# A change to a kernel

A Trainium2 kernel in Tile. Each change is traced through the code before it is run; then its result is given, and at the end why.

## The inputs

From the reference program:

~~~python
D_MODEL = 1024
BATCH = 1
SEQ = 1024
DEPTH = 1
DEC_BATCH = 8
DEC_SEQ = 4
PAST_LEN = 8192
PAGE_SIZE = 128
N_META = 16
CHUNK = 64
BR_WIDTH = 512
N_BRANCH = 4
GLA_HEADS = 4
GLA_DK = 64
GLA_DV = BR_WIDTH // GLA_HEADS
GLA_LOWRANK = 16
GLA_GATE_NORM = 16.0
HG_HEADS = 4
HG_EXPAND = BR_WIDTH // HG_HEADS
HG_DV = BR_WIDTH // HG_HEADS
ML_HEADS = 4
ML_DH = BR_WIDTH // ML_HEADS
CONV_WIDTH = 31
CONV_CH = BR_WIDTH
EPS = 1e-6
LB_FLOOR = 1e-30
IN_SPLITS = (
    GLA_HEADS * GLA_DK, GLA_HEADS * GLA_DK, BR_WIDTH, GLA_LOWRANK, BR_WIDTH,
    HG_HEADS * HG_EXPAND, HG_HEADS * HG_EXPAND, HG_HEADS * HG_DV, BR_WIDTH,
    BR_WIDTH, BR_WIDTH, BR_WIDTH, ML_HEADS, ML_HEADS, BR_WIDTH, BR_WIDTH,
    CONV_CH, CONV_CH, BR_WIDTH,
    N_BRANCH * D_MODEL,
)
D_IN = sum(IN_SPLITS)
kernel_name = "hybrid_gla_hgrn2_mlstm_conformer_step"
_first_inputs = setup_inputs
_narrow_inputs = setup_inputs
~~~

The reference program's inputs, by name, type and shape:

~~~text
x_prompt: float32 [1, 1024, 1024]
x_sample: float32 [8, 4, 1024]
state_gla: float32 [1, 8, 4, 64, 128]
state_hgrn: float32 [1, 8, 4, 128, 128]
state_mlstm_C: float32 [1, 8, 4, 128, 128]
state_mlstm_n: float32 [1, 8, 4, 128]
state_mlstm_m: float32 [1, 8, 4]
state_conv: float32 [1, 8, 30, 512]
meta_tokens: float32 [16, 1024]
norm_w: float32 [1, 1024]
w_in: float32 [1, 1024, 11800]
gla_wgk2: float32 [1, 16, 256]
gla_bgk: float32 [1, 256]
gla_norm: float32 [1, 128]
hg_lb_logits: float32 [1, 512]
hg_norm: float32 [1, 128]
ml_bi: float32 [1, 4]
ml_bf: float32 [1, 4]
ml_norm: float32 [1, 512]
conv_w: float32 [1, 31, 512]
conv_b: float32 [1, 512]
conv_ln_g: float32 [1, 512]
conv_ln_b: float32 [1, 512]
w_branch: float32 [1, 4, 512, 1024]
w_out: float32 [1, 1024, 1024]
final_norm: float32 [1024]
~~~

## The kernel

This version passes the check below. Parts that the changes do not touch are left out, as marked.

~~~python
from contextlib import ExitStack
import numpy as np
import concourse.bass as bass
import concourse.tile as tile
import concourse.bacc as bacc
from concourse import mybir
from concourse.bass_utils import run_bass_kernel_spmd as _run
from concourse._compat import with_exitstack
from concourse.masks import make_identity
F32 = mybir.dt.float32
F32R = mybir.dt.float32r
I32 = mybir.dt.int32
U8 = mybir.dt.uint8
AF = mybir.ActivationFunctionType
ALU = mybir.AluOpType
AX = mybir.AxisListType
PSUM = bass.MemoryType.PSUM
DRAM = bass.MemoryType.DRAM
NM, NPR, NSEQ, NDEC = 16, 1024, 8, 4
NP = NM + NPR
NT = NP + NSEQ * NDEC
NY = NT - NM
D = 1024
P = 128
EPS = 1e-6
BIG = 1.0e30
KD = D // P
OFF = {}
# ... lines 29 to 35 left out
DIN = _o
GA = [(0, 358), (358, 358), (716, 356)]
GY = [(16, 352), (368, 352), (720, 352)]
HT = NT // 2
HS = HT // 2
KH = KD // 2
NDIR = 4
LEVELS = [1, 2, 4, 8, 16, 32, 64]
TAIL = NT - NPR
PK = {}
# ... lines 46 to 50 left out
NPK = _o
def _level_span(h):
    return NT if h <= 2 else (NP if h <= 8 else NPR)
@with_exitstack
def trunk(ctx, tc, hx, w_in, w_sm, w_br, w_out, pk, wgk2, mlb, fnorm, s_gla, s_hg, s_c, s_n, s_m, s_cv,
# ... lines 56 to 58 left out
    V, S, G, T, DMA = nc.vector, nc.scalar, nc.gpsimd, nc.tensor, nc.sync
    cst = ctx.enter_context(tc.tile_pool(name="cst", bufs=1))
    dr = ctx.enter_context(tc.tile_pool(name="dr", bufs=1, space=DRAM))
    pools, opened = {}, {}
    def open_pool(name, **kw):
        opened[name] = tc.tile_pool(name=name, reuse_waits="tile", **kw)
        pools[name] = opened[name].__enter__()
        return pools[name]
    def close_pools(*names):
        for n in names:
            opened.pop(n).__exit__(None, None, None)
    def acc_tile(name="acc"):
        return pools["pa"].tile([P, 512], F32, name=name, tag="acc")
# ... lines 72 to 74 left out
    def const(name, shape, src, dt=F32):
        t = cst.tile(shape, dt, name=name, tag=name)
        DMA.dma_start(t, src)
        return t
    S.preload_act_table_set("natural_log_exp_and_others")
    ident = cst.tile([P, P], F32, name="ident", tag="ident")
    make_identity(nc, ident)
    ones = cst.tile([P, 1], F32, name="ones", tag="ones")
    G.memset(ones, 1.0)
    onesb = cst.tile([P, 2], F32, name="onesb", tag="onesb")
# ... lines 85 to 87 left out
    mhalf = cst.tile([P, 1], F32, name="mhalf", tag="mhalf")
    G.memset(mhalf, -0.5)
    pkt = const("pkt", [P, NPK], pk)
    def col(name, i=0):
        return pkt[:, PK[name][0] + i:PK[name][0] + i + 1]
    def mmt(name):
        return pools["pm"].tile([P, 512], F32, name=name, tag="mm")
    def rsqrt(v, r0=0):
        G.tensor_tensor(v, v, mhalf[r0:r0 + v.shape[0], 0:1].broadcast_to(list(v.shape)), ALU.pow)
        return v
    zscr = dr.tile([16, P, NY], F32, name="zscr", tag="zscr")
    rscr = dr.tile([16, NT], F32, name="rscr", tag="rscr")
    fscr = dr.tile([2, P, NT], F32, name="fscr", tag="fscr")
    gscr = dr.tile([32, P, NY], F32, name="gscr", tag="gscr")
    cscr = dr.tile([4, P, NY], F32, name="cscr", tag="cscr")
    xscr = dr.tile([2, P, KH, HT], F32, name="xscr", tag="xscr")
    sscr = dr.tile([16, P, NY], F32, name="sscr", tag="sscr")
    yscr = dr.tile([4, P, NY], F32, name="yscr", tag="yscr")
    def load_raw(src, c0, kd=KD):
        raw = pools["wp"].tile([P, KD, P], F32, name="wraw", tag="wraw")
        src = src if c0 is None else src[:, c0:c0 + P].rearrange("(k p) m -> p k m", p=P)
        DMA.dma_start(raw[:, :kd], src)
        return raw
    def split_w(raw, kd=KD, E=None, pool="wp"):
        hi = pools[pool].tile([P, KD, P], F32R, name="wh", tag="wh", bufs=2)
        lo = pools[pool].tile([P, KD, P], F32R, name="wl", tag="wl", bufs=2)
        S.activation(hi[:, :kd], raw[:, :kd], AF.Copy)
        (E or G).tensor_tensor(lo[:, :kd], raw[:, :kd], hi[:, :kd], ALU.subtract)
        return hi, lo
    def load_w(src, c0, kd=KD):
        return split_w(load_raw(src, c0, kd), kd)
    xp = open_pool("xp", bufs=1, side="right")
    xh = xp.tile([P, KD, NT], F32R, name="xh", tag="xh")
    xl = xp.tile([P, KD, NT], F32R, name="xl", tag="xl")
    with tc.tile_pool(name="x0", bufs=9, side="right", reuse_waits="tile") as x0:
        hs = []
        def load_h(i):
            n = min(P, NT - i * P)
            h = x0.tile([P, D], F32, name="h", tag="h")
            DMA.dma_start(h[:n], hx[i * P:i * P + n, :])
            hs.append((h, n))
        for i0 in (0, 3, 6):
            for i in range(i0, i0 + 3):
                load_h(i)
                h, n = hs[i]
                ss = x0.tile([P, 1], F32, name="ss", tag="ss", bufs=9)
                sq = x0.tile([P, D], F32, name="sq", tag="sq", bufs=1)
# ... lines 135 to 152 left out
    def mm3(ps, wh, wl, ah, al, kd, order=None):
        for i, k in enumerate(order or range(kd)):
            T.matmul(ps, wh(k), ah(k), start=(i == 0), stop=False)
            T.matmul(ps, wh(k), al(k), start=False, stop=False)
            T.matmul(ps, wl(k), ah(k), start=False, stop=(i == kd - 1))
    def proj_w(hi, lo, groups, evac):
        for t0, n in groups:
            ps = acc_tile()
            mm3(ps[:, :n], lambda k: hi[:, k, :], lambda k: lo[:, k, :],
                lambda k: xh[:, k, t0:t0 + n], lambda k: xl[:, k, t0:t0 + n], KD)
            evac(ps[:, :n], t0, n)
    def proj(sec, i, groups, evac):
        hi, lo = load_w(w_in, OFF[sec] + i * P)
        proj_w(hi, lo, groups, evac)
    xs = {}
    UW = 30 + NP
    STB = {"p1": 2, "u2": 2, "p5": 1, "u3": 2, "g11": 2, "sg": 2}
    def gtl(tag, shape, bufs=1, name=None, dt=F32):
        return pools["gph"].tile(shape, dt, name=name or tag, tag=tag, bufs=bufs)
    def stt(tag, name=None):
        return gtl(tag, [P, HT], STB[tag], name)
    def gate_direct(j, late=None, w=None, tmp=None):
        def ev(ps, t0, n):
            if late is not None:
                S.activation(late[:, t0 - NM:t0 - NM + n], ps, AF.Sigmoid)
                return
            g = (tmp() if tmp else stt("g11", "gd"))[:, :n]
            S.activation(g, ps, AF.Sigmoid)
            DMA.dma_start(gscr[j, :, t0 - NM:t0 - NM + n], g)
        proj_w(*(w or load_w(w_in, OFF["gate"] + j * P)), GY, ev)
    def combine_x():
        pool = open_pool("xs", bufs=1, side="right")
        sh = pool.tile([P, 3, KH, HT], F32R, name="sh", tag="sh")
        sl = pool.tile([P, 3, KH, HT], F32R, name="sl", tag="sl")
        for i, t in enumerate((xh, xl)):
            DMA.dma_start(xscr[i], t[:, 0:KH, HT:].bitcast(F32))
        s1 = [gtl("u", [P, 2, HT], name="s1a"), gtl("y", [P, 2, HT], name="s1b")]
        def put(dh, dl, r):
            S.activation(dh, r, AF.Copy)
            V.tensor_tensor(dl, r, dh, ALU.subtract)
        for k in range(KH):
# ... lines 194 to 201 left out
            for i, r in enumerate((r11, r21, r12)):
                put(sh[:, i, k], sl[:, i, k], r)
        for k in range(KH):
            put(xh[:, k, HT:], xl[:, k, HT:], s1[k // 2][:, k % 2])
        a = lambda k0, t0: (xh[:, k0:k0 + KH, t0:t0 + HT], xl[:, k0:k0 + KH, t0:t0 + HT])
        xs.update(a11=a(0, 0), a12=a(KH, 0), a22=a(KH, HT), s1=a(0, HT), s2=(sh[:, 0], sl[:, 0]),
                  s3=(sh[:, 1], sl[:, 1]), s4=(sh[:, 2], sl[:, 2]))
    def pair(c0, c1, c11, c12, c22, c21):
        wp = pools["gph"]
        r0, r1 = load_raw(w_in, c0), load_raw(w_in, c1)
        b11, b21, b12, b22 = r0[:, :KH], r0[:, KH:], r1[:, :KH], r1[:, KH:]
        w1 = split_w(r0)
        ta = wp.tile([P, KD, P], F32, name="ta", tag="tt", bufs=2)
# ... lines 215 to 218 left out
        tb = wp.tile([P, KD, P], F32, name="tb", tag="tt", bufs=2)
# ... lines 220 to 224 left out
        ps = lambda tag: [pools["ps"].tile([P, 512], F32, name="s" + tag, tag="a" if tag == "a" else "r",
                                           bufs=2 if tag == "a" else 5)[:, :HS] for _ in range(2)]
        def prod(w, o, x, s, out, start, stop):
            xa, xb = (t[:, :, s * HS:(s + 1) * HS] for t in xs[x])
            for k in range(KH):
                wh, wl = w[0][:, o + k], w[1][:, o + k]
                T.matmul(out, wh, xa[:, k], start=start and k == 0, stop=False, skip_group_check=True)
                T.matmul(out, wh, xb[:, k], start=False, stop=False, skip_group_check=True)
                T.matmul(out, wl, xa[:, k], start=False, stop=stop and k == KH - 1, skip_group_check=True)
        h = lambda t, s: t[:, s * HS:(s + 1) * HS]
        a, b, c = ps("a"), ps("b"), ps("c")
        p1, u2 = stt("p1"), stt("u2")
        for s in range(2):
            prod(w1, 0, "a11", s, a[s], True, True)
            S.activation(h(p1, s), a[s], AF.Copy)
        for s in range(2):
            prod(w2, KH, "s2", s, b[s], True, True)
            V.tensor_tensor(h(u2, s), h(p1, s), b[s], ALU.add)
        p5, u3 = stt("p5"), stt("u3")
        for s in range(2):
            prod(w2, 0, "s1", s, c[s], True, True)
            S.activation(h(p5, s), c[s], AF.Copy)
        for s in range(2):
            prod(w1, KH, "a12", s, a[s], False, True)
            c11(s, a[s])
        d = ps("d")
        for s in range(2):
            prod(w3, 0, "s3", s, d[s], True, True)
            S.activation(h(u3, s), d[s], AF.Copy)
        V.tensor_tensor(u3, u3, p5, ALU.add)
        V.tensor_tensor(u3, u3, u2, ALU.add)
        c22(u3)
        for s in range(2):
            prod(w4, 0, "s4", s, c[s], False, True)
            V.tensor_tensor(h(p1, s), h(u2, s), c[s], ALU.add)
        c12(p1)
        for s in range(2):
            prod(w3, KH, "a22", s, d[s], False, True)
            V.tensor_tensor(h(u2, s), h(u2, s), d[s], ALU.add)
        c21(u2)
    def pair_to(sec, i, dst, func, times=False, base=0):
        g11 = stt("g11")
        o = OFF[sec] + i * P
        i += base
        def c11(s, ps):
            g = g11[:, s * HS:(s + 1) * HS]
            S.activation(g, ps, func)
            if times:
                V.tensor_tensor(g, ps, g, ALU.mult)
            if s == 1:
                DMA.dma_start(dst[i, :, 0:HT - NM], g11[:, NM:])
        def rest(j, second):
            def ev(t):
                if times:
                    sg = stt("sg")
                    S.activation(sg, t, func)
                    V.tensor_tensor(t, t, sg, ALU.mult)
                elif func != AF.Copy:
                    S.activation(t, t, func)
                if second:
                    DMA.dma_start(dst[j, :, HT - NM:], t)
                else:
                    DMA.dma_start(dst[j, :, 0:HT - NM], t[:, NM:])
            return ev
        pair(o, o + P, c11, rest(i + 1, False), rest(i + 1, True), rest(i, True))
    def conv_pair(i):
        u = gtl("u", [P, UW + NSEQ * 34])
        us = u[:, UW:].rearrange("p (s x) -> p s x", x=34)
        G.memset(u[:, 0:30], 0.0)
        def c11(s, ps):
            S.activation(u[:, 30 + s * HS:30 + (s + 1) * HS], ps, AF.Sigmoid)
        def c12(t):
            V.tensor_tensor(u[:, 30:30 + HT], t, u[:, 30:30 + HT], ALU.mult)
        held = []
        def c21(t):
            S.activation(t, t, AF.Sigmoid)
            m = NP - HT
            V.tensor_tensor(u[:, 30 + HT:UW], held[0][:, :m], t[:, :m], ALU.mult)
            x3 = lambda v: v[:, m:].rearrange("p (s j) -> p s j", j=NDEC)
            V.tensor_tensor(us[:, :, 30:34], x3(held[0]), x3(t), ALU.mult)
        pair(OFF["cb"] + i * P, OFF["ca"] + i * P, c11, c12, held.append, c21)
        return u, us
    def conv_taps(i, u, us):
# ... lines 308 to 310 left out
        ps = mmt("cvp")
        for a in range(2):
            T.transpose(ps[:, 120 * a:120 * a + 120], cvT[:, a], ident[:120, :120])
        S.activation(us[:, :, 0:30], ps[:, :240].rearrange("p (s j) -> p s j", j=30), AF.Copy)
        y = gtl("y", [P, NY])
        w = lambda j: col("conv_w", i * 31 + j)
# ... lines 317 to 319 left out
        pr = tc.cur_priority
        tc.cur_priority = pr + 700
        win = y[:, :NDEC * NSEQ * 31].rearrange("p (t s j) -> p t s j", s=NSEQ, j=31)
        for t in range(NDEC):
            V.tensor_tensor(win[:, t], us[:, :, t:t + 31], w31.unsqueeze(1).broadcast_to([P, NSEQ, 31]), ALU.mult)
        V.tensor_reduce(ysm, win, AX.X, ALU.add)
        V.tensor_scalar(y[:, NPR:], y[:, NPR:], col("conv_b", i), None, ALU.add)
        V.tensor_scalar(ymain, u[:, NM:NM + NPR], w(0), col("conv_b", i), ALU.mult, ALU.add)
        for j in range(1, 31):
            V.scalar_tensor_tensor(ymain, u[:, NM + j:NM + j + NPR], w(j), ymain, ALU.mult, ALU.add)
        DMA.dma_start(yscr[i], y)
        tc.cur_priority = pr
    def conv_states(i, u, us):
        cvs = gtl("cvT", [120, 2, P], name="cvs")
        cvo = stt("sg", "cvo")[:30, :P]
        cs = gtl("cs", [P, NSEQ, 30])
        G.tensor_copy(cs, us[:, :, 4:34])
        ps = mmt("cvo")
        T.transpose(ps[:30, 2 * P:3 * P], u[:, UW - 30:UW], ident)
        for a in range(2):
            T.transpose(ps[:120, a * P:(a + 1) * P], cs[:, 4 * a:4 * a + 4, :].rearrange("p s j -> p (s j)"), ident)
        S.activation(cvo, ps[:30, 2 * P:3 * P], AF.Copy)
        S.activation(cvs, ps[:120, :2 * P].rearrange("p (a c) -> p a c", a=2), AF.Copy)
        DMA.dma_start(p_cv[:, i * P:(i + 1) * P], cvo)
        for a in range(2):
            DMA.dma_start(o_cv[4 * a:4 * a + 4, :, i * P:(i + 1) * P].rearrange("b j c -> (b j) c"), cvs[:, a])
    def small():
        shi, slo = load_w(w_sm, None)
        glr = gtl("glr", [96, NT], dt=F32R)
        G.memset(glr.bitcast(F32), 0.0)
        mlbt = cst.tile([8, 1], F32, name="mlbt", tag="mlbt")
        DMA.dma_start(mlbt, mlb)
        wgr = stt("sg", "wgr")[:16, :256]
        DMA.dma_start(wgr, wgk2)
        wg = gtl("cvT", [96, 256], name="wg", dt=F32R)
        G.memset(wg.bitcast(F32), 0.0)
        V.tensor_copy(wg[0:16], wgr)
        V.tensor_copy(wg[64:80], wgr)
        V.tensor_tensor(wg[32:48], wgr, wg[0:16], ALU.subtract)
        def ev(ps, t0, n):
            g3 = [glr[r:r + 16, t0:t0 + n] for r in (0, 32, 64)]
            S.activation(g3[0], ps[0:16], AF.Copy)
            S.activation(g3[1], ps[0:16], AF.Copy)
            V.tensor_tensor(g3[2], ps[0:16], g3[0], ALU.subtract)
            gl8 = stt("sg", "gl8")[:8, :n]
            S.activation(gl8, ps[32:40], AF.Identity, bias=mlbt)
            DMA.dma_start(rscr[8:16, t0:t0 + n], gl8)
        proj_w(shi, slo, GA, ev)
        for p in range(2):
            for t0, n in GA:
                ps = mmt("gps")
                T.matmul(ps[:, :n], wg[:, p * P:(p + 1) * P], glr[:, t0:t0 + n], start=True, stop=True)
                gx = stt("sg", "gx")[:, :n]
                V.tensor_scalar(gx, ps[:, :n], col("bgk", p), None, ALU.add)
                DMA.dma_start(fscr[p, :, t0:t0 + n], gx)
    open_pool("gph", bufs=1)
    gate_direct(0, w=w0)
    gate_direct(1)
    small()
    for j in range(2, NDIR):
        gate_direct(j)
    combine_x()
    close_pools("pm", "pa")
    open_pool("ps", bufs=2, space=PSUM)
    open_pool("pm", bufs=1, space=PSUM)
    LATE = (8, 9)
    NFILL = 16
    fill = list(range(32 - NFILL, 32))
    todo = [("gate", i, gscr, AF.Sigmoid) for i in range(NDIR, 32 - NFILL, 2) if i not in LATE]
    todo += [("cg", i, cscr, AF.Copy) for i in (0, 2)]
    todo += [(sec, i, sscr, AF.Sigmoid, sec != "mo", 4 * n) for n, sec in ((3, "mo"), (0, "gg"), (1, "hg"), (2, "mg"))
             for i in (0, 2)]
    for i in range(4):
        cu = conv_pair(i)
        pair_to(*todo.pop(0))
        conv_taps(i, *cu)
        pair_to(*todo.pop(0))
        conv_states(i, *cu)
        pair_to(*todo.pop(0))
    for t in todo:
        pair_to(*t)
    for i, t in enumerate((xh, xl)):
        DMA.dma_start(t[:, 0:KH, HT:].bitcast(F32), xscr[i])
    close_pools("xs", "gph", "pm", "ps")
    open_pool("pa", bufs=3, space=PSUM)
    open_pool("pt", bufs=2, space=PSUM)
    open_pool("pm", bufs=3, space=PSUM)
    mx = open_pool("mx", bufs=1)
    lvf = mx.tile([P, 9, 129], F32, name="lvf", tag="vt", bufs=4).rearrange("p a b -> p (a b)")
    lvm = cst.tile([P, 640], U8, name="lvm", tag="lvm")
    lvmt = cst.tile([TAIL, 168], U8, name="lvmt", tag="lvmt")
    DMA.dma_start(lvf[:, 0:640], c_lvl)
    DMA.dma_start(lvf[:TAIL, 640:808], c_lvt)
    V.tensor_copy(lvm, lvf[:, 0:640])
    V.tensor_copy(lvmt, lvf[:TAIL, 640:808])
    lvl = lvm[:, 0:448].rearrange("p (a b) -> p a b", a=7)
    lvt = lvmt[:, 0:96].rearrange("p (a b) -> p a b", a=4)
    neg = const("neg", [P, P], c_neg)
    negt = const("negt", [TAIL, TAIL], c_negt)
    vmask = const("vmask", [96, 2 * NSEQ], c_vm)
    nmask = cst.tile([96, NSEQ], F32R, name="nmask", tag="nmask")
    V.tensor_copy(nmask, vmask[:, NSEQ:])
    lbt = cst.tile([P, 4, 4], F32, name="lbt", tag="lbt")
    lg = pkt[:, PK["lb"][0]:PK["lb"][1]]
    e0, lbA, oml, kb = lbt[:, 0], lbt[:, 1], lbt[:, 2], lbt[:, 3]
    V.tensor_tensor(e0, lg, lg, ALU.subtract)
    S.activation(e0, e0, AF.Exp)
    V.reciprocal(kb, e0)
    V.tensor_tensor(e0, e0, kb, ALU.mult)
    V.tensor_tensor(e0, e0, e0, ALU.subtract)
    V.tensor_scalar(lbA, e0, 1e-30, None, ALU.max)
    V.tensor_scalar(oml, e0, -1.0, 1.0, ALU.mult, ALU.add)
    V.tensor_tensor(kb, lbA, e0, ALU.subtract)
    attb, att8b = [], []
    for i in range(2):
        t = mx.tile([P, 8, P], F32, name=f"att{i}", tag=f"att{i}")
        G.memset(t, 0.0)
        attb.append(t)
        t = mx.tile([TAIL, TAIL], F32, name=f"att8{i}", tag=f"att8{i}")
        G.memset(t, 0.0)
        att8b.append(t)
    WT = 64 + TAIL
    qblk2 = mx.tile([P, (NSEQ + 1) * WT], F32, name="qblk", tag="qblk")
    G.memset(qblk2, 0.0)
    qblkb = [qblk2[:, 0:480], qblk2[:, 480:960]]
    cnt = {"att": 0}
    def nxt(lst, key):
        cnt[key] += 1
        return lst[cnt[key] % len(lst)]
    def tl(tag, shape=None, bufs=None, name=None):
        return mx.tile(shape or [P, NT], F32, name=name or tag, tag=tag, bufs=bufs)
    QUADS = [(0, 4), (4, 8), (8, 9)]
    def csz(c):
        return min(P, NT - c * P)
    def to_tok(src, dst, pool=False):
        for c0, c1 in QUADS:
            ps = acc_tile("tta") if pool else mmt("tt")
            n = csz(c0)
            for c in range(c0, c1):
                T.transpose(ps[:n, (c - c0) * P:(c - c0 + 1) * P], src[:, c * P:c * P + n], ident)
            S.activation(dst[:n, c0:c1, 0:P], ps[:n, :(c1 - c0) * P].rearrange("p (c d) -> p c d", d=P), AF.Copy)
    def silu_evac(dst, off=0):
        def ev(ps, t0, n):
            d = dst[:, t0 - off:t0 - off + n]
            S.activation(d, ps, AF.Sigmoid)
            V.tensor_tensor(d, ps, d, ALU.mult)
        return ev
    def copy_evac(dst, scale=1.0):
        def ev(ps, t0, n):
            S.activation(dst[:, t0:t0 + n], ps, AF.Copy, scale=scale)
        return ev
    def split3(x, lo, tag, bufs, ps, w=None):
        d = mx.tile([96, P], F32R, name=tag, tag=tag, bufs=bufs)
        T.transpose(ps[:96, :P], x.rearrange("p a b -> p (a b)"), ident)
        r = slice(32 * lo, 32 * lo + 32)
        if w is None:
            S.activation(d, ps[:96, :P], AF.Copy)
            V.tensor_tensor(d[r], ps[r, :P], d[r], ALU.subtract)
        else:
            S.activation(d, ps[:96, :P], AF.Identity, scale=w)
            V.scalar_tensor_tensor(d[r], ps[r, :P], w[r], d[r], ALU.mult, ALU.subtract)
        return d
    def to_tok_v(src, dst):
        sv = src.rearrange("p (c t) -> p c t", t=P)
        for b in range(4):
            m = 9 if b < 2 else 8
            for i in range(4):
                V.transpose(dst[32 * b:32 * b + 32, 0:m, 32 * i:32 * i + 32],
                            sv[32 * i:32 * i + 32, 0:m, 32 * b:32 * b + 32])
    def vtok(sec, i, ones_col=False):
        vf = tl("vf", [P, 9 * P], 1)
        G.memset(vf[:, NT:NT + 16], 0.0)
        x9 = tl("x9", [P, 3, NT - NP], 1)
        def ev(ps, t0, n):
            S.activation(vf[:, t0:t0 + n], ps, AF.Copy)
            if t0 + n == NT:
                S.activation(x9, ps[:, NP - t0:].unsqueeze(1).broadcast_to([P, 3, NT - NP]), AF.Copy)
        proj(sec, i, GA, ev)
        vt = tl("vt", [P, 9, 129], 4)
        (to_tok_v(vf, vt) if ones_col else to_tok(vf, vt, True))
        v9 = split3(x9, 1, "v9", 4, acc_tile("v9p"))
        if ones_col:
            G.memset(vt[:, :, 128:129], 1.0)
        return vt, v9
    def levels(qv, nh, k, f):
        tot = tl("tot", [P, 1072], 1)
        atts = [(nxt(attb, "att"), att8b[cnt["att"] % 2]) for _ in range(nh)]
        rw = P // nh
        tots = [f]
        o = 0
        for h in LEVELS:
            nb = _level_span(h) // (2 * h)
            pv = tots[-1][:, :2 * nb].rearrange("p (b two) -> p b two", two=2)
            nx = tot[:, o:o + nb]
            V.tensor_tensor(nx, pv[:, :, 0], pv[:, :, 1], ALU.mult)
            tots.append(nx)
            o += nb
        for li, h in enumerate(LEVELS):
            pair = nh == 1 and h == 1
            na = 2 if nh == 1 and h == 2 else nh
            w = (TAIL if h <= 2 else NM) if h <= 8 else 0
            top = nh == 1 and h == 64
            half = nh == 1 and h == 32
            rows = 64 if top else P
            def moving(t0, n):
                if pair:
                    return qv[:, 0, t0:t0 + n]
                return qv[:, 0:na, t0:t0 + n].rearrange("p a (b two h) -> p a b two h", two=2, h=h)[:, :, :, 1, :]
            def out(t, n):
                return t[:, :n] if pair else t[:, :na * (n // 2)].rearrange("p (a b h) -> p a b h", a=na, h=h)
            for g in range(2):
                ps = pools["pt"].tile([P, 4, P], F32, name="lv", tag="lv")
                for c in range(4):
                    t0 = (g * 4 + c) * P
                    if half:
                        for b in (0, 64):
                            T.matmul(ps[b:b + 32, c, 0:32], k[:, t0 + b:t0 + b + 32], qv[:, 0, t0 + b + 32:t0 + b + 64],
                                     start=True, stop=True)
                    else:
                        T.matmul(out(ps[:rows, c], P), k[:, t0:t0 + rows], moving(t0, P), start=True, stop=True)
                tl_ = g == 1 and h <= 8
                if tl_:
                    pst = mmt("lvt")
                    T.matmul(out(pst[:w], w), k[:, NPR:NPR + w], moving(NPR, w), start=True, stop=True)
                s0, s1 = (0, NPR // 2) if g == 0 else (NPR // 2, _level_span(h))
                nb = (s1 - s0) // (2 * h)
                kv = k[:, s0:s1].rearrange("p (b two h) -> p b two h", two=2, h=h)
                pv = tots[li][:, s0 // h:s1 // h].rearrange("p (b two) -> p b two", two=2)
                for i in range(nh):
                    r = slice(i * rw, (i + 1) * rw)
                    qx = qv[r, i, s0:s1].rearrange("p (b two h) -> p b two h", two=2, h=h)
                    if pair:
                        V.tensor_tensor(qx[:, :, :, 0], qx[:, :, :, 0], pv[r, :, 0:1].broadcast_to([rw, nb, 2]), ALU.mult)
                    else:
                        V.tensor_tensor(qx[:, :, 1], qx[:, :, 1], pv[r, :, 0:1].broadcast_to([rw, nb, h]), ALU.mult)
                V.tensor_tensor(kv[:, :, 0, :], kv[:, :, 0, :], pv[:, :, 1:2].broadcast_to([P, nb, h]), ALU.mult)
                def put(dst, src, mask, n, np_, nc4, i, diag):
                    if pair:
                        d = dst[:np_]
                        m = mask[:np_, :n]
                        x = src[:np_, :, :n]
                        m = m.unsqueeze(1).broadcast_to([np_, nc4, n])
                    elif diag:
                        d = dst[:np_].rearrange("p c (b two) -> p c b two", two=2)[:, :, :, 1]
                        m = mask[:np_, :n // 2].unsqueeze(1).broadcast_to([np_, nc4, n // 2])
                        x = src[:np_, :, n // 2:n]
                    else:
                        d = dst[:np_].rearrange("p c (b two h) -> p c b two h", two=2, h=h)[:, :, :, 1, :]
                        m = mask[:np_, :n // 2].rearrange("p (b h) -> p b h", h=h).unsqueeze(1)
                        m = m.broadcast_to([np_, nc4, n // 2 // h, h])
                        x = src[:np_, :, i * (n // 2):(i + 1) * (n // 2)].rearrange("p c (b h) -> p c b h", h=h)
                    V.copy_predicated(d, m, x)
                for i, (att, att8) in enumerate(atts):
                    d = att[:, g * 4:g * 4 + 4]
                    if half:
                        for b in (0, 64):
                            V.tensor_copy(d[b:b + 32, :, b + 32:b + 64], ps[b:b + 32, :, 0:32])
                        continue
                    put(d, ps, lvm[:, 448:576] if pair else lvl[:, li], P, rows, 4, i, False)
                    if tl_:
                        put(att8[:, :w].unsqueeze(1), pst.unsqueeze(1), lvmt[:, 96:144] if pair else lvt[:, li], w, w, 1, i, False)
                if nh == 1 and h == 2:
                    put(atts[0][0][:, g * 4:g * 4 + 4], ps, lvm[:, 576:640], P, P, 4, 0, True)
                    if tl_:
                        put(atts[0][1].unsqueeze(1), pst.unsqueeze(1), lvmt[:, 144:168], w, w, 1, 0, True)
        return atts, tots[7], tots[4], tots[2]
    def qblk_for(q, i):
        qb = qblkb[i]
        dst = qb[:, 64:64 + 8 * 52].rearrange("p (s x) -> p s x", x=52)[:, :, 0:4]
        G.tensor_copy(dst, q[:, NP:NT].rearrange("p (s j) -> p s j", j=NDEC))
        G.tensor_copy(qb[:, 0:NM], q[:, NPR:NP])
        return lambda s: qb[:, s * TAIL:(s + 1) * TAIL]
    def qblk_both(qv):
        for i in range(2):
            r = slice(64 * i, 64 * i + 64)
            c = WT + 64 * i + NM
            for s in range(NSEQ):
                e = c + s * (WT + NDEC)
                G.tensor_copy(qblk2[r, e:e + NDEC], qv[r, i, NP + s * NDEC:NP + (s + 1) * NDEC])
            G.tensor_copy(qblk2[r, 64 * i:64 * i + NM], qv[r, i, NPR:NP])
        return lambda s: qblk2[:, s * WT:(s + 1) * WT]
    def vblk_for(v9, s0, s1):
        n = s1 - s0
        vb = mx.tile([96, 4, P], F32R, name="vb", tag="vb", bufs=2)[:, :n]
        V.tensor_tensor(vb, v9.unsqueeze(1).broadcast_to([96, n, P]),
                        vmask[:, s0:s1].unsqueeze(2).broadcast_to([96, n, P]), ALU.mult)
        return vb
    def z_out(o, rstd, nw, gate, zi, mu=None):
        if mu is not None:
            for c in range(9):
                n = csz(c)
                V.tensor_scalar(o[:n, c], o[:n, c], mu[:n, c:c + 1], rstd[:n, c:c + 1], ALU.add, ALU.mult)
        else:
            for a in (0, 4):
                V.tensor_tensor(o[:, a:a + 4], o[:, a:a + 4], rstd[:, a:a + 4].unsqueeze(2).broadcast_to([P, 4, P]),
                                ALU.mult)
            V.tensor_scalar(o[:TAIL, 8], o[:TAIL, 8], rstd[:TAIL, 8:9], None, ALU.mult)
        for c0, c1 in QUADS:
            n = csz(c0)
            ps = mmt("zt")
            for c in range(c0, c1):
                T.transpose(ps[:, (c - c0) * P:(c - c0) * P + n], o[:n, c, :], ident[:n, :n])
            a = NM if c0 == 0 else 0
            e = (c1 - c0 - 1) * P + n
            t0 = c0 * P + a - NM
            V.scalar_tensor_tensor(gate[:, t0:t0 + e - a], ps[:, a:e], nw, gate[:, t0:t0 + e - a], ALU.mult, ALU.mult)
        DMA.dma_start(zscr[zi], gate)
    def rms(os, epss):
        n = len(os)
        sq = tl("sall", [P, 9, P], 1, name="sq")
        ms = tl("ms", [P, 18], 1)
        G.memset(ms, 1.0)
        for i, o in enumerate(os):
            for a in (0, 4):
                S.activation(sq[:, a:a + 4], o[:, a:a + 4], AF.Square)
                V.tensor_reduce(ms[:, 9 * i + a:9 * i + a + 4], sq[:, a:a + 4], AX.X, ALU.add)
            S.activation(sq[:TAIL, 8], o[:TAIL, 8], AF.Square, accum_out=ms[:TAIL, 9 * i + 8:9 * i + 9])
        ms = ms[:, :9 * n]
        V.tensor_scalar(ms, ms, 1.0 / P, EPS * epss, ALU.mult, ALU.add)
        return rsqrt(ms)
    def filler():
        gate_direct(fill.pop(0), tmp=lambda: tl("gd", [P, 352], 1))
    def linear_unit(uid, qv, nh, k, f, prod, vts, s0, epss, finish, pout, sout):
        rw = P // nh
        if nh == 2:
            ps = mmt("dg")
            for c in range(9):
                n = csz(c)
                T.matmul(ps[:n, 2 * c:2 * c + 2], prod[:, c * P:c * P + n], onesb, start=True, stop=True)
            dg = tl("dg", [P, 18], 2)
            V.tensor_copy(dg[:, 0:16], ps[:, 0:16])
            V.tensor_copy(dg[:TAIL, 16:18], ps[:TAIL, 16:18])
            dgv = dg.rearrange("p (c a) -> p c a", a=2)
        atts, tot128, tot16, tot4 = levels(qv, nh, k, f)
        for _ in range(3 - nh):
            filler()
        kt = tl("kt", [P, 9, P], 1)
        to_tok(k, kt)
        xk = tl("xk", [P, 3, NT - NP], 1)
        V.tensor_copy(xk, k[:, NP:NT].unsqueeze(1).broadcast_to([P, 3, NT - NP]))
        k9 = split3(xk, 2, "k9", 1, mmt("k9p"))
        sall = tl("sall", [P, 9, P], 1)
        for c0, c1 in QUADS:
            n = csz(c0) if c0 < 8 else NM
            ps = mmt("ds")
            for c in range(c0, c1):
                for i, (vt, _) in enumerate(vts):
                    r = slice(i * rw, (i + 1) * rw)
                    T.matmul(ps[r, (c - c0) * P:(c - c0 + 1) * P], kt[:n, c, r], vt[:n, c, 0:P], start=True, stop=True)
            for c in range(c0, c1):
                dsp = ps[:, (c - c0) * P:(c - c0 + 1) * P]
                if c == 0:
                    V.tensor_copy(sall[:, 0], dsp)
                else:
                    sc = tot128[:, c:c + 1] if c < 8 else tot16[:, 64:65]
                    V.scalar_tensor_tensor(sall[:, c], sall[:, c - 1], sc, dsp, ALU.mult, ALU.add)
        pout(sall[:, 8])
        outs = []
        for hi_, ((vt, _), (att, att8)) in enumerate(zip(vts, atts)):
            o = tl("o", [P, 9, P], 2)
            if nh == 2:
                G.tensor_tensor(o[:, 0:8], vt[:, 0:8, 0:P], dgv[:, 0:8, hi_:hi_ + 1].broadcast_to([P, 8, P]), ALU.mult)
                G.tensor_tensor(o[:TAIL, 8], vt[:TAIL, 8, 0:P], dgv[:TAIL, 8, hi_:hi_ + 1].broadcast_to([TAIL, P]), ALU.mult)
            qh = qv[:, hi_]
            for c0, c1 in QUADS[:2]:
                ps = mmt("op")
                for c in range(c0, c1):
                    op = ps[:, (c - c0) * P:(c - c0 + 1) * P]
                    T.matmul(op, att[:, c, :], vt[:, c, 0:P], start=True, stop=(c == 0))
                    if c > 0:
                        T.matmul(op, qh[:, c * P:(c + 1) * P], sall[:, c - 1], start=False, stop=True)
                pv = ps.rearrange("p (c d) -> p c d", d=P)
                if nh == 2:
                    V.tensor_tensor(o[:, c0:c1], o[:, c0:c1], pv, ALU.add)
                else:
                    S.activation(o[:, c0:c1], pv, AF.Copy)
            outs.append(o)
        ps = mmt("op")[:, :P]
        qb = qblk_both(qv) if nh == 2 else qblk_for(qv[:, 0], uid % 2)
        w = WT if nh == 2 else TAIL
        for s in range(1, NSEQ + 2):
            s %= NSEQ + 1
            T.matmul(ps[:w], qb(s), s0[:, s - 1] if s else sall[:, 7], start=(s == 1), stop=False)
        for hi_, ((vt, _), (_, att8)) in enumerate(zip(vts, atts)):
            T.matmul(ps[64 * hi_:64 * hi_ + TAIL], att8, vt[:TAIL, 8, 0:P], start=False, stop=True)
        for hi_, o in enumerate(outs):
            pv = ps[64 * hi_:64 * hi_ + TAIL]
            if nh == 2:
                V.tensor_tensor(o[:TAIL, 8], o[:TAIL, 8], pv, ALU.add)
            else:
                S.activation(o[:TAIL, 8], pv, AF.Copy)
        rs = rms(outs, epss)
        for hi_, o in enumerate(outs):
# ... lines 713 to 721 left out
    def gla_unit(p):
# ... lines 723 to 728 left out
        S.activation(f, f, AF.Exp, scale=1.0 / 16.0)
# ... lines 730 to 732 left out
        def ev(ps, t0, n):
            V.tensor_tensor(prod[:, t0:t0 + n], ps, k[:, t0:t0 + n], ALU.mult)
            for i, r in ((0, slice(0, 64)), (1, slice(64, 128))):
                V.tensor_tensor(qg[r, i, t0:t0 + n], ps[r], f[r, t0:t0 + n], ALU.mult)
# ... lines 737 to 741 left out
        for i in range(2):
            g = tl("gt", [P, NY], 2)
            DMA.dma_start(g, sscr[2 * p + i])
            gates.append(g)
        s0 = tl("s0", [P, NSEQ, 129], 1)[:, :, 0:P]
        DMA.dma_start(s0, s_gla[:, 2 * p:2 * p + 2].rearrange("b h k v -> (h k) b v"))
# ... lines 748 to 754 left out
        def evf(ps, t0, n):
            S.activation(f[:, t0:t0 + n], ps, AF.Sigmoid)
            S.activation(k[:, t0:t0 + n], ps, AF.Sigmoid, scale=-1.0)
            V.tensor_scalar(f[:, t0:t0 + n], f[:, t0:t0 + n], oml[:, h:h + 1], lbA[:, h:h + 1], ALU.mult, ALU.add)
            V.tensor_scalar(k[:, t0:t0 + n], k[:, t0:t0 + n], oml[:, h:h + 1], kb[:, h:h + 1], ALU.mult, ALU.subtract)
# ... lines 760 to 774 left out
    cols = cst.tile([P, 9, 12], F32, name="cols", tag="cols")
    cols9 = cst.tile([96, 4], F32, name="cols9", tag="cols9")
    def row(name, tag="vt", n=4):
        return tl(tag, [P, 9, 129], n, name=name).rearrange("p a b -> p (a b)")[:, :NT]
    def logsig(x, ab):
        V.scalar_tensor_tensor(ab, x, -1.0, x, ALU.mult, ALU.min)
        S.activation(ab, ab, AF.Exp)
        S.activation(ab, ab, AF.Ln, bias=1.0)
        V.scalar_tensor_tensor(x, x, 0.0, ab, ALU.min, ALU.subtract)
    def ml_rows():
# ... lines 785 to 800 left out
        V.tensor_tensor(tmp8, first(lf), m0, ALU.add)
        V.tensor_tensor(first(ig), first(ig), tmp8, ALU.max)
        G.memset(first(lf), -BIG)
        m = segm
        V.tensor_tensor_scan(m, lf, ig, 0.0, ALU.add, ALU.max)
        V.tensor_tensor(b, b, m, ALU.subtract)
        u, w = lf, ig
# ... lines 808 to 824 left out
    def ml_cols(ct):
        for c in range(9):
            n = min(P, NT - c * P)
            ps = mmt("cps")
            T.transpose(ps[:n, :96], ct[:96, c * P:c * P + n], ident[:96, :96])
            V.tensor_copy(cols[:n, c, :].rearrange("p (a b) -> p a b", b=4),
                          ps[:n, :96].rearrange("p (a b) -> p a b", b=32)[:, :, 0:4])
        ps = mmt("cps")
        x = tl("xk", [96, 3, NT - NP], 1)
        G.tensor_copy(x, ct[:96, NP:NT].unsqueeze(1).broadcast_to([96, 3, NT - NP]))
        T.transpose(ps[:96, :96], x.rearrange("p a b -> p (a b)"), ident[:96, :96])
        V.tensor_copy(cols9, ps[:96, 32:36])
    nT = cst.tile([P, 36], F32, name="nT", tag="nT")
    n0T = cst.tile([P, 32], F32, name="n0T", tag="n0T")
    def ml_n0():
        r = tl("n0", [32, P], 1)
        DMA.dma_start(r, s_n.rearrange("b h k -> (b h) k"))
        ps = mmt("n0p")
        T.transpose(ps[:, :32], r, ident[:32, :32])
        V.tensor_copy(n0T, ps[:, :32])
    def ml_unit(h):
# ... lines 846 to 880 left out
        ps = mmt("spt")
# ... lines 882 to 909 left out
        for a in range(0, 9, 3):
            ps = mmt("hp")
            for c in range(a, a + 3):
                n = csz(c)
                op = ps[:n, (c - a) * 129:(c - a + 1) * 129]
                if c < 8:
                    T.matmul(op, sd[:, c, :], vt[:, c, :], start=True, stop=(c == 0))
                    if c > 0:
                        T.matmul(op, q[:, c * P:(c + 1) * P], call[:, c - 1], start=False, stop=True)
                else:
                    T.matmul(op, dmt, vt[:n, 8, :], start=True, stop=False)
                    qb = qblk_for(q, h % 2)
                    for s in range(NSEQ + 1):
                        T.matmul(op, qb(s), c0t[:, s - 1] if s else call[:, 7], start=False, stop=(s == NSEQ))
            for n, c1, c2 in ((P, a, min(a + 3, 8)), (TAIL, 8, a + 3)):
                if c1 >= c2:
                    continue
                pv = ps[:n, (c1 - a) * 129:(c2 - a) * 129].rearrange("p (c d) -> p c d", d=129)
                V.tensor_tensor(rd[:n, c1:c2], pv[:, :, P], cols[:n, c1:c2, 8 + h], ALU.max)
                V.scalar_tensor_tensor(rd[:n, c1:c2], pv[:, :, P], -1.0, rd[:n, c1:c2], ALU.mult, ALU.max)
                V.reciprocal(rd[:n, c1:c2], rd[:n, c1:c2])
                for c in range(c1, c2):
# ... lines 932 to 937 left out
        ps = mmt("sdn")[:, :NSEQ]
        T.matmul(ps, k9, nmask, start=True, stop=True)
# ... lines 940 to 956 left out
    def ml_nout():
        ps = mmt("nps")
        T.transpose(ps[:36, :P], nT, ident)
        r = tl("n0", [36, P], 1, name="nout")
        V.tensor_copy(r, ps[:36, :P])
        DMA.dma_start(p_n, r[0:4])
        DMA.dma_start(o_n.rearrange("b h k -> (b h) k"), r[4:36])
# ... lines 964 to 982 left out
    mixed = [mxp.tile([P, NY], F32, name=f"mix{j}", tag=f"mix{j}") for j in range(8)]
    def ztl(tag, bufs, name=None, dt=F32):
        return zp.tile([P, NY], dt, name=name or tag, tag=tag, bufs=bufs)
    def wx(name, dt=F32):
        return mxp.tile([P, NY], dt, name=name, tag="wx", bufs=4)
    def conv_norm(c):
# ... lines 989 to 993 left out
        ps = mmt("yt")
# ... lines 995 to 998 left out
        mu, vc = mxp.tile([P, 1], F32, name="mu", tag="mu", bufs=2), mxp.tile([P, 1], F32, name="vc", tag="vc", bufs=2)
        S.activation(yt[:n], ps[:n], AF.Copy, accum_out=mu[:n])
        V.tensor_scalar(mu[:n], mu[:n], 1.0 / 512, None, ALU.mult)
        V.tensor_scalar(yt[:n], yt[:n], mu[:n], None, ALU.subtract)
# ... lines 1003 to 1006 left out
        ps = mmt("yb")
# ... lines 1008 to 1017 left out
    def load_z(b):
        zs = []
        for k in range(4):
            zr = ztl("zr", 2)
            DMA.dma_start(zr, zscr[4 * b + k])
            if b in (0, 3):
                zh, zl = (zq.tile([P, NY], F32R, name=t, tag=t, bufs=4) for t in ("zh", "zl"))
            else:
                zh, zl = ztl("zh", 5, dt=F32R), ztl("zl", 5, dt=F32R)
            S.activation(zh, zr, AF.Copy)
            V.tensor_tensor(zl, zr, zh, ALU.subtract)
            zs.append((zh, zl))
        return zs
    def branch(b, j, zs, gt, first):
        bh, bl = load_w(w_br[b * 512:(b + 1) * 512], j * P, 4)
        for t0, n in GY:
            t0 -= NM
            ps = acc_tile()
            mm3(ps[:, :n], lambda k: bh[:, k, :], lambda k: bl[:, k, :],
                lambda k: zs[k][0][:, t0:t0 + n], lambda k: zs[k][1][:, t0:t0 + n], 4)
            if first:
                V.tensor_tensor(mixed[j][:, t0:t0 + n], ps[:, :n], gt[:, t0:t0 + n], ALU.mult)
            else:
                V.tensor_tensor(gt[:, t0:t0 + n], ps[:, :n], gt[:, t0:t0 + n], ALU.mult)
                G.tensor_tensor(mixed[j][:, t0:t0 + n], mixed[j][:, t0:t0 + n], gt[:, t0:t0 + n], ALU.add)
    woh, wol = {}, {}
    def split_wo(k):
        r = ztl("zr", 2, "wor")[:, :D]
        DMA.dma_start(r, w_out[k * P:(k + 1) * P, :])
        if k < 5:
            h_, l_ = ztl("zh", 5, "woh", F32R), ztl("zl", 5, "wol", F32R)
        elif k == 7:
            h_, l_ = ztl("gt", 3, "woh", F32R), ztl("gt", 3, "wol", F32R)
        else:
            h_, l_ = wx("woh", F32R), wx("wol", F32R)
        S.activation(h_[:, :D], r, AF.Copy)
        V.tensor_tensor(l_[:, :D], r, h_[:, :D], ALU.subtract)
        woh[k], wol[k] = [h_[:, :512], h_[:, 512:D]], [l_[:, :512], l_[:, 512:D]]
# ... lines 1056 to 1058 left out
    for b in order:
# ... lines 1060 to 1066 left out
        for j in range(8):
            if b == 1:
                conv_norm(j)
            elif b == 0 and j == 0:
                conv_norm(8)
            gt = late.get(b * 8 + j) or ztl("gt", 3)
            if b * 8 + j not in late:
                DMA.dma_start(gt, gscr[b * 8 + j])
            branch(b, j, zs, gt, b == 1)
            if b == 3 and j < 7:
                split_wo(j)
            if j == (1 if b == 1 else 0) and b != 3:
                znext = load_z(order[order.index(b) + 1])
        if b != 3:
# ... lines 1081 to 1085 left out
    for j in range(8):
        h_ = mp.tile([P, NY + NY - NPR], F32R, name="mh", tag=f"mh{j}")
        l_ = mp.tile([P, NPR], F32R, name="mlo", tag=f"ml{j}")
        S.activation(h_[:, :NY], mixed[j], AF.Copy)
        V.tensor_tensor(l_, mixed[j][:, :NPR], h_[:, :NPR], ALU.subtract)
        V.tensor_tensor(h_[:, NY:], mixed[j][:, NPR:], h_[:, NPR:NY], ALU.subtract)
        mh.append(h_)
        ml.append(l_)
    fn = mxp.tile([P, NY], F32, name="fn", tag="mix0")[:, :D]
    DMA.dma_start(fn, fnorm.broadcast_to([P, D]))
    for i in range(9):
        t0 = i * P
        n = min(P, NY - t0)
        h = mxp.tile([P, NY], F32, name="hres", tag=f"mix{1 + i % 3}")[:n, :D]
        DMA.dma_start(h, hx[NM + t0:NM + t0 + n, :])
        sq = mxp.tile([P, NY], F32, name="sqo", tag=f"mix{4 + i % 2}")[:n, :D]
        ss = mxp.tile([P, 2], F32, name="sso", tag="sso", bufs=2)[:n]
        for q in range(2):
# ... lines 1104 to 1108 left out
            else:
                for w in (woh, wol):
                    for k in range(8):
                        T.matmul(ps[:2 * n], mh[k][:, t0:t0 + 2 * n], w[k][q], start=(w is woh and k == 0),
                                 stop=(w is wol and k == 7))
                V.tensor_tensor(hq, hq, ps[n:2 * n], ALU.add)
            V.tensor_tensor(hq, hq, ps[:n], ALU.add)
# ... lines 1116 to 1121 left out
        for c in (slice(0, D),) if i < 8 else (slice(0, 512), slice(512, D)):
            V.scalar_tensor_tensor(h[:, c], h[:, c], rs, fn[:n, c], ALU.mult, ALU.mult)
            DMA.dma_start(dst[:, c], h[:, c])
    close_pools("mp", "mxp", "zp", "wp", "pm", "pt", "pa")
def _consts():
    s = np.arange(P)
    lvl = np.zeros((P, 7, 64), np.float32)
    lvt = np.zeros((TAIL, 4, 24), np.float32)
    def pair(n):
        t = np.arange(n)
        odd = t.reshape(-1, 2)[:, 1]
        m1 = t[:, None] == (t - t % 2)[None]
        m1 |= (t[:, None] == t[None]) & (t % 2 == 0)[None]
        return np.concatenate([m1, t[:, None] == odd[None]], axis=1).astype(np.float32)
    seg = np.concatenate([np.zeros(16, int), 1 + np.arange(32) // 4])
    for i, h in enumerate(LEVELS):
        t = np.arange(P).reshape(-1, 2, h)[:, 1, :].reshape(-1)
        lvl[:, i, :] = (s[:, None] // (2 * h) == t[None] // (2 * h)) & (s[:, None] % (2 * h) < h)
        if h <= 8:
            w = TAIL if h <= 2 else NM
# ... lines 1142 to 1154 left out
    vm = np.concatenate([vm, vm & (r // 32 != 1)], axis=1).astype(np.float32)
    lvl = np.concatenate([lvl.reshape(P, -1), pair(P)], axis=1)
    lvt = np.concatenate([lvt.reshape(TAIL, -1), pair(TAIL)], axis=1)
    return lvl, lvt, neg, negt, segm, vm
def kernel(**inputs):
    a = {k: np.asarray(v) for k, v in inputs.items()}
    def pcol(v):
        v = v.reshape(-1)
        return v.reshape(-1, P).T
# ... lines 1164 to 1168 left out
    mlb = np.concatenate([a["ml_bi"][0], a["ml_bf"][0]]).reshape(8, 1)
    lvl, lvt, neg, negt, segm, vm = _consts()
    w_sm = np.zeros((P, KD, P), np.float32)
    for c0, sec, w in ((0, "glr", 16), (32, "mi", 4), (36, "mf", 4)):
        w_sm[:, :, c0:c0 + w] = a["w_in"][0][:, OFF[sec]:OFF[sec] + w].reshape(KD, P, w).transpose(1, 0, 2)
    arrays = [("hx", hx), ("w_in", a["w_in"][0]), ("w_sm", w_sm), ("w_br", a["w_branch"][0].reshape(2048, D)),
# ... lines 1175 to 1177 left out
              ("s_n", a["state_mlstm_n"][0]), ("s_m", a["state_mlstm_m"][0]), ("s_cv", a["state_conv"][0]),
              ("c_lvl", lvl), ("c_lvt", lvt), ("c_neg", neg), ("c_negt", negt), ("c_seg", segm), ("c_vm", vm)]
    arrays = [(n, np.ascontiguousarray(v)) for n, v in arrays]
    outs = [("yp", (NPR, D)), ("ys", (32, D)), ("p_gla", (4, 64, 128)), ("p_hg", (4, 128, 128)),
            ("p_c", (4, 128, 128)), ("p_n", (4, 128)), ("p_m", (1, 4)), ("p_cv", (30, 512)),
            ("o_gla", (8, 4, 64, 128)), ("o_hg", (8, 4, 128, 128)), ("o_c", (8, 4, 128, 128)),
            ("o_n", (8, 4, 128)), ("o_m", (8, 4)), ("o_cv", (8, 30, 512))]
    nc = bacc.Bacc("TRN2", target_bir_lowering=False, num_devices=1)
    args = [nc.dram_tensor(n, v.shape, mybir.dt.from_np(v.dtype), kind="ExternalInput").ap() for n, v in arrays]
    args += [nc.dram_tensor(n, s, F32, kind="ExternalOutput").ap() for n, s in outs]
# ... lines 1188 to 1197 left out
~~~

## The check

Each version is built for the chip and then run in the instruction-level simulator with its race detector on. The run must end, and the outputs must be finite and agree with the reference within bounds. A version can fail by a data race, a semaphore race, a deadlock, NaN or inf, wrong values, a read of memory that it has not written, or a refusal by the build. The simulator fills memory that was never written with NaN and refuses most reads of bytes that still belong to an earlier tile. Tile gives a tile its slot at its first write; tiles of one tag take their slots in the order in which the code first writes them, while other ready work may be reordered; a deadlock over slots is found when the kernel is built. The race detector takes semaphore waits and drains, with what follows from them, as order. Queue order serves between TensorE's matmuls and transposes, except in the row-tile case below; on another engine it does not order a compute instruction's write after an earlier compute instruction's read, whatever the distance. It also counts as data races, when nothing orders them, two engines on one PSUM bank and 32-partition quadrant, reads included; two matmuls from different row tiles of one tiling mode into one bank and quadrant; and two Pool instructions in which different Q7 cores both read or both write the same 16 partitions, the cores being counted from each operand's start partition. A wait on an engine's compute instruction covers its earlier compute instructions. Most reads of SBUF or PSUM bytes last written under another tensor's name are refused, padding included.

## Change 1, to the kernel above

~~~diff
--- before.py
+++ after.py
@@ -442,6 +442,11 @@
     qblk2 = mx.tile([P, (NSEQ + 1) * WT], F32, name="qblk", tag="qblk")
     G.memset(qblk2, 0.0)
     qblkb = [qblk2[:, 0:480], qblk2[:, 480:960]]
+    lvps = []
+    for i in range(2):
+        t = pools["pt"].tile([P, 4, P], F32, name=f"lv{i}", tag=f"lv{i}", bufs=1)
+        V.memset(t, 0.0)
+        lvps.append(t)
     cnt = {"att": 0}
     def nxt(lst, key):
         cnt[key] += 1
@@ -518,9 +523,8 @@
             pair = nh == 1 and h == 1
             na = 2 if nh == 1 and h == 2 else nh
             w = (TAIL if h <= 2 else NM) if h <= 8 else 0
-            top = nh == 1 and h == 64
-            half = nh == 1 and h == 32
-            rows = 64 if top else P
+            step = max(2 * h, 32)
+            rows = h if h >= 16 else 32
             def moving(t0, n):
                 if pair:
                     return qv[:, 0, t0:t0 + n]
@@ -528,15 +532,16 @@
             def out(t, n):
                 return t[:, :n] if pair else t[:, :na * (n // 2)].rearrange("p (a b h) -> p a b h", a=na, h=h)
             for g in range(2):
-                ps = pools["pt"].tile([P, 4, P], F32, name="lv", tag="lv")
+                ps = lvps[(2 * li + g) % 2]
                 for c in range(4):
-                    t0 = (g * 4 + c) * P
-                    if half:
-                        for b in (0, 64):
-                            T.matmul(ps[b:b + 32, c, 0:32], k[:, t0 + b:t0 + b + 32], qv[:, 0, t0 + b + 32:t0 + b + 64],
-                                     start=True, stop=True)
-                    else:
-                        T.matmul(out(ps[:rows, c], P), k[:, t0:t0 + rows], moving(t0, P), start=True, stop=True)
+                    for b in range(0, P, step):
+                        t0 = (g * 4 + c) * P + b
+                        if pair:
+                            d = ps[b:b + rows, c, b:b + step]
+                        else:
+                            d = ps[b:b + rows, c, :na * 64].rearrange("p (a x) -> p a x", a=na)
+                            d = d[:, :, b // 2:(b + step) // 2].rearrange("p a (b h) -> p a b h", h=h)
+                        T.matmul(d, k[:, t0:t0 + rows], moving(t0, step), start=True, stop=True, skip_group_check=True)
                 tl_ = g == 1 and h <= 8
                 if tl_:
                     pst = mmt("lvt")
@@ -571,11 +576,12 @@
                     V.copy_predicated(d, m, x)
                 for i, (att, att8) in enumerate(atts):
                     d = att[:, g * 4:g * 4 + 4]
-                    if half:
-                        for b in (0, 64):
-                            V.tensor_copy(d[b:b + 32, :, b + 32:b + 64], ps[b:b + 32, :, 0:32])
+                    if h >= 32:
+                        for b in range(0, P, step):
+                            x = i * 64 + b // 2
+                            S.activation(d[b:b + h, :, b + h:b + 2 * h], ps[b:b + h, :, x:x + h], AF.Copy)
                         continue
-                    put(d, ps, lvm[:, 448:576] if pair else lvl[:, li], P, rows, 4, i, False)
+                    put(d, ps, lvm[:, 448:576] if pair else lvl[:, li], P, P, 4, i, False)
                     if tl_:
                         put(att8[:, :w].unsqueeze(1), pst.unsqueeze(1), lvmt[:, 96:144] if pair else lvt[:, li], w, w, 1, i, False)
                 if nh == 1 and h == 2:
~~~

### Trace

1. The hunks, in order.
- Hunk 1: two persistent PSUM tiles `lv0`, `lv1` of [128, 4, 128] fp32 in pool `pt`, `bufs=1` each, zeroed by `V.memset`.
- Hunk 2: `top` and `half` are removed; `step = max(2h, 32)`, and `rows = h` for h ≥ 16, else 32.
- Hunk 3: `ps = lvps[(2*li+g) % 2]`; one matmul per block `b` of `step` tokens, into partitions b..b+rows.
- Hunk 4: for h ≥ 32 ScalarE copies the blocks into `att`; `put` now reads all 128 partitions.

2. Space and legality of hunk 1. Each tile is 4·128·4 = 2048 bytes, one bank. Before, tag `lv` with the pool's `bufs=2` took two banks; now two tags with one slot each take two. With `pa` at 3 and `pm` at 3 the total stays 8. A VectorE fp32 write to PSUM is a 4-byte write and is legal. No printed line uses `pools["pt"]` elsewhere. `ml_unit` is partly left out, and its printed PSUM tiles come from `mmt`. Each tag holds exactly one tile, so no slot wait can form a cycle.

3. Slot index. (2·li+g) % 2 = g, so g=0 always uses `lv0` and g=1 `lv1`. Each level rewrites a bank that the previous level's `put` or copy read. These are accesses to one tile, so Tile tracks write-after-read and serializes two engines on one bank of a tensor. The removed `tile()` call carried the slot-release wait; the tile's own access history now gives that order.

4. Matmul geometry. In `T.matmul(d, k[:, t0:t0 + rows], moving(t0, step), ...)` the contraction covers 128 partitions, so all matmuls share row tile 0. Output starts by level:
- h=1,2,4,8: step 32, rows 32, b = 0, 32, 64, 96.
- h=16: step 32, rows 16, same b.
- h=32: step 64, rows 32, b = 0, 64.
- h=64: step 128, rows 64, b = 0.
The Trainium skill, "TensorE: Matmul & The Clock Gate", allows an output start of 0, 32, 64 or 96 as the column tile, and reports a 4×4 packing measured. It also notes, with the XBUS table, that quadrant 3 has a hardware bug, marked "not supported". That note concerns bus selection; it does not say that an output at partition 96 is refused. Start 96 is new relative to the printed matmuls (0 and 64) and remains a build risk.

5. Shapes. `moving(t0, step)` gives [128, na, step/2h, h]. The destination slice `b//2:(b+step)//2` is step/2 wide and is split into (step/2h, h), which matches. For h=64, nh=2: moving [128,2,1,64], `d` [64,2,1,64], columns 0..127. For h=2, nh=1 (na=2): moving [128,2,8,2], `d` [32,2,8,2] at columns a·64 + b/2 + 0..15. For `pair`: moving [128,32], `d` [32,32] at columns b..b+31.

6. Do the columns land where `put` expects them? The old full matmul put odd-half query j of chunk c at column a·64 + j, with j = block·h + offset. A query block starting at token b has j from b/2, so the new position is identical. For `pair` the old column was the token index, and the new one is b..b+31, also identical. The new code computes only the diagonal 32-blocks of the old product.

7. Are the masked-in entries all computed? `lvl[:, i, :] = (s//(2h) == t//(2h)) & (s % (2h) < h)`. For 2h ≤ 32 the key s and query t share a 2h block, hence the same 32-block: computed. For h=16 the mask also needs s % 32 < 16, which is rows b..b+15: computed with rows=16. The `pair` mask `m1` has s = t − t%2, in the same 32-block. The diagonal mask `t[:, None] == odd[None]` reads `src[:, :, 64:128]` at h=2: column 64+j is token 4·(j//2)+2+j%2 of `qv[:, 1]`, while the mask row is 2j+1. For j=15 the token is 31 and the row 31; for j=16 the token is 34 and the row 33; for j=63 the token is 127 and the row 127. Row 2j+1 and column j both fall in 32-block j//16, so those entries are written. How `qv[:, 1]` is laid out sits in left-out lines and is unchanged.

8. Masked-out entries. `copy_predicated` now reads off-diagonal bytes that this level's matmuls do not write. Who wrote them under this name? `V.memset(t, 0.0)` covers the whole of `lv0` and `lv1` before the first `levels` call, and the tiles are never released. Later they hold finite products of earlier levels. The first read therefore meets zeros, and nothing belongs to another tile.

9. Written-bits. Every matmul has `start=True, stop=True`. The Trainium skill, "PSUM — Partial Sum Buffer", states that a first matmul clears bits, not data, over the bank and quadrant and overwrites its own elements. Nothing accumulates, so c=1 clearing the bits of c=0 leaves its data readable. Different column tiles in one bank write disjoint partitions, and all are the same row tile, so queue order serves.

10. ScalarE copies. h=32, b=0: `ps[0:32, :, i·64 : i·64+32]` goes to `att[0:32, 4g:4g+4, 32:64]`. b=64: x = i·64+32, source partitions 64..95, destination columns 96..127. The matmul wrote a=i, columns 32..63 of that half, so these agree. h=64: `ps[0:64, :, i·64 : i·64+64]` goes to columns 64..127. These rectangles are exactly where the old mask was 1: for h=32, s%64<32 against the odd half of the same 64-block; for h=64, s<64 against tokens 64..127. For nh=2 the old predicated copy left the rest at the memset zero, and the new copy leaves it untouched too.

11. Engine pairs on a bank. At h ≥ 32 only ScalarE reads `ps`, since `tl_` needs h ≤ 8 and the diagonal `put` needs h=2. VectorE read the same bank at h=16, then TensorE wrote it, then ScalarE reads: each edge is a tracked dependency on one tile. From h=64 to the next unit's h=1 the chain is ScalarE read, TensorE write, VectorE read. For nh=2 the copies for i=0 and i=1 are reads on one engine.

12. `att` writes by ScalarE. These follow the earlier unit's TensorE read `T.matmul(op, att[:, c, :], ...)` and the VectorE predicated writes of lower levels; all are on the tracked tile `att{i}`, so Tile places the waits. The in-place updates of `qx` and `kv` still follow the matmuls of their g, now more of them, and each matmul reads tokens inside group g's range: the last trip has t0 = 7·128+96 = 992, ending at 1023.

13. Weighing. No certain fault was found in values, bits, ordering or space. The riskiest new access is the full-partition `put` read of bytes that no matmul of that level wrote, closed by `V.memset(t, 0.0)` on persistent tiles. The remaining doubt is a build refusal of the output at partition 96 or of the strided 4-D output, which the skill's list of column starts and the matching shapes make less likely. The forecast is a pass.

Verdict before the run: it passes the check (chance of passing: 80 in 100).

### Result

The version passed the check. It also gave the right result on a Trainium2 chip.

## Why change 1 passed

A near version read memory that it had not written, or went out of bounds:

~~~text
RuntimeError: Attempt to read data for psum tensor lv_5921 (id: 219) accessed memory that's potentially conflicting with
  - xt_245 (line 94, id: 16)
  - gps_616 (line 94, id: 35)
  - sd_5465 (line 225, id: 205)
~~~

From that version to this one:

~~~diff
--- before.py
+++ after.py
@@ -443,4 +443,9 @@
     G.memset(qblk2, 0.0)
     qblkb = [qblk2[:, 0:480], qblk2[:, 480:960]]
+    lvps = []
+    for i in range(2):
+        t = pools["pt"].tile([P, 4, P], F32, name=f"lv{i}", tag=f"lv{i}", bufs=1)
+        V.memset(t, 0.0)
+        lvps.append(t)
     cnt = {"att": 0}
     def nxt(lst, key):
@@ -528,5 +533,5 @@
                 return t[:, :n] if pair else t[:, :na * (n // 2)].rearrange("p (a b h) -> p a b h", a=na, h=h)
             for g in range(2):
-                ps = pools["pt"].tile([P, 4, P], F32, name="lv", tag="lv")
+                ps = lvps[(2 * li + g) % 2]
                 for c in range(4):
                     for b in range(0, P, step):
~~~

The weak place is `put(d, ps, ..., P, P, 4, i, False)`. Its `V.copy_predicated` reads all 128 partitions of `ps`, while the new matmuls write only diagonal blocks. At h=1 with nh=1, partitions 0..31 get columns 0..31 of each `c`, yet columns 0..127 are read; at h=16, partitions 16..31 get no write at all. The mask discards those values, but the read still names the bytes.

The check's rule decides it: most reads of SBUF or PSUM bytes last written under another tensor's name are refused. The near version kept `ps = pools["pt"].tile([P, 4, P], F32, name="lv", tag="lv")`, a fresh tile on each trip. Its message shows `lv_5921` read over bytes of `xt_245`, `gps_616` and `sd_5465`, earlier PSUM tiles at those addresses. The reading instruction is not named; it is likely this `copy_predicated`. In the original kernel the same allocation was safe because each matmul wrote the whole rectangle that was read afterwards.

Hunk 1 creates `lv0` and `lv1` once and covers each with `V.memset(t, 0.0)`. Hunk 2, `ps = lvps[(2 * li + g) % 2]`, reuses them, so every byte read was last written under that name. By the Trainium skill, "PSUM — Partial Sum Buffer", `start=True` clears bits and leaves data, so the unwritten bytes stay finite. The near version on a chip: not run.

The trace in hindsight. No step's conclusion is found false, but two sentences are too broad. Step 6 says that only the diagonal 32-blocks are computed; that holds for h ≤ 16, while at h=32 and h=64 the matmuls compute keys b..b+h-1 against queries b+h..b+2h-1. Step 10 says that the old copy left the rest at the memset zero; part of that rest holds values from lower levels, and both versions leave it untouched. Step 8 decided it, by asking who wrote the masked-out bytes under this name and finding `V.memset(t, 0.0)` on persistent tiles; the near version's message confirms that risk as the real one. The result settles the doubts of steps 4 and 13: the outputs at partition 96 and the strided 4-D outputs were built, and the chip run was right. The openings of `pa`, `pt` and `pm` that step 2 counts are printed; it rested on left-out lines for possible `pt` users, in `ml_unit` among others, and step 7 on left-out lines for the layout of `qv[:, 1]`; the pass bears both out.

To carry over. When a matmul is shrunk to write only part of a PSUM tile, compare the written region with the full access pattern of every reader, masked `copy_predicated` reads included, and check that the remainder was written under the same tile's name before the first read.
